# A change to a kernel

A Trainium2 kernel in Tile. Each change is traced through the code before it is run; then its result is given, and at the end why.

## The inputs

From the reference program:

~~~python
D_MODEL = 1024
BATCH = 1
SEQ = 256
DEPTH = 2
GRID_W = 64
EPS = 1e-6
NA_HEADS = 8
NA_HEAD_DIM = 64
NA_WIN_R = 8
NA_WIN_C = 16
NA_QCOLS = 16
NA_KCOLS = 2 * NA_WIN_C
GLA_HEADS = 4
GLA_DK = 64
GLA_DV = 128
GLA_GATE_RANK = 16
GLA_GATE_TAU = 16.0
GLA_CHUNK = 64
MLA_HEADS = 4
MLA_Q_RANK = 256
MLA_KV_RANK = 256
MLA_NOPE = 128
MLA_ROPE = 64
MLA_V = 128
MLA_QBLOCK = 128
ROPE_THETA = 10000.0
D_FF = 2816
N_BRANCH = 3
NA_W = NA_HEADS * NA_HEAD_DIM
GLA_QK_W = GLA_HEADS * GLA_DK
GLA_V_W = GLA_HEADS * GLA_DV
MLA_QK_HEAD = MLA_NOPE + MLA_ROPE
MLA_V_W = MLA_HEADS * MLA_V
IN_SPLITS = (NA_W, NA_W, NA_W,
             GLA_QK_W, GLA_QK_W, GLA_V_W, GLA_V_W, GLA_GATE_RANK, GLA_GATE_RANK,
             MLA_Q_RANK, MLA_KV_RANK, MLA_ROPE,
             N_BRANCH * D_MODEL)
D_IN = 6752
HEAD_DIM = 64
D_MIX = D_MODEL
FOX_HEADS = D_MIX // (4 * HEAD_DIM)
FOX_WIDTH = FOX_HEADS * HEAD_DIM
CONV_CH = D_MIX // 4
CONV_TAPS = 31
NSA_HEADS = D_MIX // (2 * HEAD_DIM)
def setup_inputs(seed=0):
    out = dict(first_inputs(seed))
    for name, value in second_inputs(seed + 1).items():
        if name != "x":
            out[name + "_2"] = value
    return out
def setup_inputs(seed=0):
    import zlib
    import numpy as np
    out = dict(_drawn_inputs(seed))
    spreads = {}
    factors = {'na_q_norm': 7.321,
     'na_k_norm': 7.357,
     'na_rpb': 3.915,
     'gla_gf_bias': 3.577,
     'gla_gb_bias': 3.606,
     'mla_cq_norm': 8.0,
     'mla_ckv_norm': 8.0,
     'mla_q_norm': 8.0,
     'mla_k_norm': 8.0,
     'norm_g_2': 6.583,
     'conv_b_2': 6.529,
     'conv_ln_g_2': 8.0,
     'conv_ln_b_2': 8.0,
     'cmp_pe_k_2': 8.0,
     'cmp_pe_v_2': 4.428,
     'final_g_2': 7.493,
     'gla_gb_up': 2.815}
    for name, (base, spread) in spreads.items():
        noise = np.random.default_rng([zlib.crc32(name.encode()), seed]).standard_normal(out[name].shape)
        drawn = base * np.exp(spread * noise) if base else spread * noise
        out[name] = jnp.asarray(drawn.astype(out[name].dtype))
    for name, factor in factors.items():
        out[name] = (out[name] * factor).astype(out[name].dtype)
    return out
~~~

## The kernel

This version passes the check below. Parts that the changes do not touch are left out, as marked.

~~~python
from contextlib import ExitStack
import numpy as np
import concourse.bass as bass
import concourse.tile as tile
from concourse import mybir
from concourse.masks import make_identity
F32 = mybir.dt.float32
F32R = mybir.dt.float32r
BF16 = mybir.dt.bfloat16
U32 = mybir.dt.uint32
AF = mybir.ActivationFunctionType
OP = mybir.AluOpType
AX = mybir.AxisListType
P = 128
T = 256
D = 1024
KD = 8
FF = 2816
NF = 22
W2CUT = ((0, 7), (7, 7), (14, 8))
EPS = 1e-6
NEG = -1e30
SPARE = 128
STREAM, LOAD = ((0, 0),), ((16, 112), (80, 112))
BIG = 3e38
UNITS = "a0 a1 a2 a3 f0 b0 f1 b1 b2 b3".split()
class Pack:
    def __init__(self):
        self.at, self.parts, self.n = {}, [], 0
    def add(self, name, a):
        a = np.asarray(a, np.float32).reshape(P, -1)
        self.at[name] = (self.n, self.n + a.shape[1])
        self.parts.append(a)
        self.n += a.shape[1]
    def array(self):
        return np.concatenate(self.parts, 1)
def chunks(v):
    return np.asarray(v).reshape(-1, P).T
def rows(v):
    v = np.asarray(v).reshape(1, -1)
    return np.broadcast_to(v, (P, v.shape[1]))
def constants():
    c = Pack()
    i = np.arange(P)
    same = (i[:, None] // 64) == (i[None, :] // 64)
# ... lines 46 to 57 left out
    def cs(half, theta, expo):
        inv = (theta ** (-expo)).astype(np.float32)
        ang = t.astype(np.float32)[:, None] * inv[None, :]
        ang = ang.astype(np.float64)
        f = lambda a: a.astype(np.float32).reshape(2, P, half).transpose(1, 0, 2)
        return f(np.cos(ang)), f(np.sin(ang))
# ... lines 64 to 71 left out
    e[:30] = np.tile(16 * np.arange(15) + 31, 2)
    at = lambda a: a.transpose(1, 0, 2).reshape(T, 16)[e]
# ... lines 74 to 82 left out
def constants_2():
    c = Pack()
    i, h, t = np.arange(P), np.arange(4), np.arange(T)
    bd = np.broadcast_to((i[:, None] // 32 == h)[:, :, None], (P, 4, 64))
    c.add("bd", np.where(bd, 1.0, 0.0))
    tri = np.stack([((tb * P + i)[:, None] <= t[None, :]) for tb in range(2)], 1)
    c.add("cumT", np.where(tri, -1.0, 0.0))
    return c.array()
def masks_u32():
    i = np.arange(P)
    same = (i[:, None] // 64) == (i[None, :] // 64)
    r, q = i[:, None], i[None, :]
    return np.concatenate([same & (r <= q), same & (r > q)], 1).astype(np.uint32)
def lay(I):
    I = {k: np.asarray(v) for k, v in I.items()}
    A = {}
# ... lines 99 to 107 left out
    def aform(w, per):
        n = w.shape[1]
        return w.reshape(KD // per, per, P, n).transpose(0, 2, 1, 3).reshape(KD // per, P, per * n)
    def bform(w, per):
        k, m = w.shape[0] // P, w.shape[1] // P
        return w.reshape(k, P, m // per, per, P).transpose(2, 1, 3, 0, 4).reshape(m // per, P, per * k * P)
    def quarters(w):
        return w.reshape(2, 4, P, 4, 2, P).transpose(0, 3, 2, 4, 1, 5).reshape(2, 4, P, 1024)
    mA, mM, uq, ukv, mG, mB, mO, p1, up, rpb = ([] for _ in range(10))
    for l in range(2):
# ... lines 118 to 134 left out
        p.add("naq", np.tile(I["na_q_norm"][l], 2))
        p.add("nak", np.tile(I["na_k_norm"][l], 2))
# ... lines 137 to 194 left out
def fl(a):
    n = len(a.shape)
    return a if n == 2 else a.rearrange("p a b -> p (a b)" if n == 3 else "p a b c -> p (a b c)")
def cut(a, n):
    return a.rearrange("p (n d) -> p n d", n=n)
def wide(a, n):
    return a.unsqueeze(2).broadcast_to([a.shape[0], a.shape[1], n])
def over(a, n):
    return a.unsqueeze(1).broadcast_to([a.shape[0], n, a.shape[1]])
def tok(tb):
    return slice(tb * P, (tb + 1) * P)
class Kernel:
    LOOK = 2
    def __init__(s, es, tc, i, names):
        s.tc, s.nc, s.i, s.names = tc, tc.nc, i, names
        s.V, s.A, s.G, s.T = tc.nc.vector, tc.nc.scalar, tc.nc.gpsimd, tc.nc.tensor
        s.cp = es.enter_context(tc.tile_pool(name="cp", bufs=1))
        s.wp = es.enter_context(tc.tile_pool(name="wp", bufs=2))
        s.kp = es.enter_context(tc.tile_pool(name="kp", bufs=2))
        s.pd = es.enter_context(tc.tile_pool(name="pd", bufs=3, space=bass.MemoryType.PSUM))
        s.pa = es.enter_context(tc.tile_pool(name="pa", bufs=5, space=bass.MemoryType.PSUM))
        s.tasks, s.now, s.todo, s.there = [], 0, [], set()
    def C(s, name, shape, dt=F32):
        return s.cp.tile(shape, dt, tag=name, name=name)
    def W(s, tag, shape, dt=F32, bufs=2):
        return s.kp.tile(shape, dt, tag=tag, name=tag, bufs=bufs)
    def K2(s, name, shape, dt=F32):
        return s.kp.tile(shape, dt, tag="k2", name=name, bufs=12)
    def B4(s, name, shape, dt=F32):
        return s.kp.tile(shape, dt, tag="b4", name=name, bufs=13)
    def M2(s, name, shape, dt=F32):
        return s.kp.tile(shape, dt, tag="m2", name=name, bufs=5)
    def D(s):
        return s.pd.tile([P, 512], F32, tag="d", name="pd")
    def S(s):
        return s.pa.tile([P, 512], F32, tag="a", name="pa")
    def Y(s):
        return s.B4("yh", [P, 4, T], F32R), s.B4("yl", [P, 4, T], F32R)
    def stream(s, slabs):
        s.slabs, s.loaded, s.ready, s.pos, s.nslab = slabs, [], [], 0, 0
    def fetch(s, between=(None,), q=None):
# ... lines 236 to 239 left out
        raw = s.wp.tile([P, 1024], F32, tag="raw", name="raw", bufs=5)
        w = cols // len(between)
        for j, f in enumerate(between):
            a = slice(j * w, (j + 1) * w)
            (q or s.nc.sync).dma_start(raw[:, a], src[:, a])
            if f:
                f()
        s.loaded.append((raw, cols, gain, places))
    def convert(s, n=1):
        if not s.loaded:
            return
        raw, cols, gain, places = s.loaded.pop(0)
        H, L = (s.wp.tile([P, 1024 + SPARE], F32R, tag=n, name=n, bufs=3)[:, o:o + 1024] for n, o in zip("HL", places[s.nslab % len(places)]))
# ... lines 253 to 255 left out
        def high(g, a):
            s.A.activation(H[:, a], raw[:, a], AF.Copy, **({} if g is None else {"scale": g}))
        def low(g, a):
            if g is None:
                s.V.tensor_tensor(L[:, a], raw[:, a], H[:, a].bitcast(F32), OP.subtract)
            else:
                s.V.scalar_tensor_tensor(L[:, a], raw[:, a], g, H[:, a].bitcast(F32), OP.mult, OP.subtract)
        parts = [(g, slice(j * w, (j + 1) * w)) for j, g in enumerate(gs)]
        if n > 1:
            s.todo += [lambda f=f, p=p: f(*p) for p in parts for f in (high, low)]
# ... lines 266 to 268 left out
    def flush(s):
        while s.todo:
            s.todo.pop(0)()
    def start(s, g, load):
# ... lines 273 to 288 left out
        def squares():
            q = [s.K2("sq", [P, 512]) for _ in range(4)]
            s.ss = s.W("ss", [P, 512], bufs=1)
            for j in range(4):
                s.A.activation(q[j], fl(s.xT[:, 2 * j:2 * j + 2]), AF.Square)
                yield 1
            for a, b in ((0, 1), (2, 3), (0, 2)):
                s.G.tensor_tensor(q[a], q[a], q[b], OP.add)
            s.G.tensor_tensor(s.ss[:, :T], q[0][:, :T], q[0][:, T:], OP.add)
        s.spawn(squares())
    def take(s, ahead=True):
        s.flush()
        r = s.ready.pop(0)
        if ahead:
            s.ahead()
        return r
    def ahead(s):
        s.fetch()
        s.convert()
    def spawn(s, gen, delay=2):
        t = [s.now + delay, gen]
        s.tasks.append(t)
        return t
    def tick(s):
        s.now += 1
        if s.todo:
            s.todo.pop(0)()
        for t in list(s.tasks):
            if t[0] <= s.now and t in s.tasks:
                s.step(t)
    def step(s, t):
        d = next(t[1], None)
        if d is None:
            s.tasks.remove(t)
        else:
            t[0] = s.now + d
    def begin(s, gen):
        t = s.spawn(gen)
        s.step(t)
        return t
    def until(s, *names):
        while not s.there.issuperset(names):
            yield 1
    def busy(s, ts):
        return any(t in s.tasks for t in ts)
    def need(s, ts):
        while s.busy(ts):
            s.tick()
    def mm3(s, out, lh, ll, rh, rl, start, stop):
        s.T.matmul(out, lh, rh, start=start, stop=False)
        s.T.matmul(out, lh, rl, start=False, stop=False)
        s.T.matmul(out, ll, rh, start=False, stop=stop)
    def split(s, h, l, src):
        s.A.activation(h, src, AF.Copy)
        s.V.tensor_tensor(l, src, h.bitcast(F32), OP.subtract)
    def rs(s, out, ss, n):
        s.G.tensor_scalar(out, ss, 1.0 / n, EPS, OP.mult, OP.add)
        s.G.tensor_tensor(out, out, s.mhalf[:, : out.shape[-1]], OP.pow)
    def trans(s, src, n, out=None):
        pt = s.S() if out is None else out
        for c in range(n):
            s.T.transpose(pt[:, tok(c)], src[:, tok(c)], s.ident)
        return pt
    def xn(s, k, g, sq=True):
        s.A.activation(s.xh[:, k], s.xT[:, k], AF.Copy, scale=g[:, k:k + 1])
        s.V.scalar_tensor_tensor(s.xl[:, k], s.xT[:, k], g[:, k:k + 1], s.xh[:, k].bitcast(F32), OP.mult, OP.subtract)
        if sq:
            s.xss(k)
    def xss(s, k):
        if k % 2 == 0:
            return
        if k == 1:
            s.ss = s.W("ss", [P, 512], bufs=1)
        q = s.ss if k == 1 else s.W("sq", [P, 512], bufs=1)
        s.A.activation(q, fl(s.xT[:, k - 1:k + 1]), AF.Square)
        if k > 1:
            s.G.tensor_tensor(s.ss, s.ss, q, OP.add)
        if k == 7:
            s.G.tensor_tensor(s.ss[:, :T], s.ss[:, :T], s.ss[:, T:], OP.add)
    def stats(s, delay=4):
        m, rb = s.m, s.rb = s.W("m", [P, 2]), s.W("rb", [P, T])
        def run():
            p = s.S()
            for tb in range(2):
                s.T.matmul(p[:, tb:tb + 1], s.ss[:, tok(tb)], s.ones[:, :1], start=True, stop=True)
            yield 1
            ms = s.W("ms", [P, 2])
# ... lines 376 to 384 left out
            for tb in range(2):
                s.T.matmul(p[:, tok(tb)], s.ones, dg[:, tb], start=True, stop=True)
            yield 1
            s.A.activation(rb, p[:, :T], AF.Copy)
# ... lines 389 to 391 left out
    def group(s, cols, per, evac):
        ps = [s.D(), s.D()]
        for k0 in range(0, KD, per):
            H, L = s.take()
            for tb in range(2):
                o, t = ps[tb][:, :cols], tok(tb)
                for kk in range(per):
                    k, c = k0 + kk, slice(kk * cols, (kk + 1) * cols)
                    s.T.matmul(o, s.xh[:, k, t], H[:, c], start=(k == 0), stop=False)
                    s.T.matmul(o, s.xh[:, k, t], L[:, c], start=False, stop=False)
# ... lines 402 to 407 left out
    def col(s, out, nk, xh, xl, slab=None, at=0):
        H, L = slab or s.take()
        for k in range(nk):
            a = slice((at * nk + k) * P, (at * nk + k + 1) * P)
            s.mm3(out, H[:, a], L[:, a], xh(k), xl(k), k == 0, k == nk - 1)
            if k % 4 == 3:
                s.tick()
# ... lines 415 to 431 left out
        ps = [s.D(), s.D(), s.D(), s.S()]
# ... lines 433 to 454 left out
    def after(s, f, a, b):
        def run():
            yield 1
            f(a)
            f(b)
        s.begin(run())
    def ffn(s, nextg, delay=5, late=True, early=4):
# ... lines 462 to 465 left out
        def gated(f, p):
            while s.busy([s.stat]) or s.now < s.gate:
                yield 1
            s.gate = s.now + 2
            t = s.K2("t256", [P, T])
            s.V.tensor_tensor(t, p[:, :T], s.rb, OP.mult)
            u = s.K2("u256", [P, T])
            s.A.activation(u, t, AF.Silu)
            yield 1
            w = s.K2("w256", [P, T])
            s.V.tensor_tensor(w, p[:, T:], u, OP.mult)
            yield from s.split_late(gh[f // 4][:, f % 4], gl[f // 4][:, f % 4], w)
        for f in range(NF):
            s.begin(gated(f, s.col2(late and f == 0, s.S() if f < early else None)))
        for m in range(KD):
            p = s.D()
            for k0, n in W2CUT:
                H, L = s.take()
                for kk in range(n):
                    k, a = k0 + kk, slice(kk * P, (kk + 1) * P)
                    s.mm3(p[:, :T], H[:, a], L[:, a], gh[k // 4][:, k % 4], gl[k // 4][:, k % 4], k == 0, k == NF - 1)
                    if kk in (3, n - 1):
# ... lines 488 to 514 left out
    def na_k(s, l):
        gk = s.W("nag", [P, 1])
        s.V.tensor_scalar(gk, s.p1("naq"), s.p1("nak"), 0.125, OP.mult, OP.mult)
        def g(tb, pt):
            if tb:
                s.V.tensor_scalar(s.kT[:, :, tok(tb)], pt, gk, None, OP.mult)
            else:
                s.A.activation(s.kT[:, :, tok(tb)], pt, AF.Copy, scale=gk)
        return s.group(512, 2, s.na_norm(g))
    def na_q(s, l):
        s.na_qT = s.B4("na_qT", [P, 4, T])
        def g(tb, pt):
            s.A.activation(s.na_qT[:, :, tok(tb)], pt, AF.Copy)
        return s.group(512, 2, s.na_norm(g))
    def scaled(s, dst, name):
        def ev(ps):
            for tb in range(2):
                s.A.activation(dst[:, tb], ps[tb], AF.Copy, scale=s.m[:, tb:tb + 1])
                yield 2
            s.there.add(name)
        return ev
    def na_bias(s, l, pair):
        bias = s.W("nab", [P, 768]).rearrange("p (h r c) -> p h r c", h=2, r=6)
        s.nc.gpsimd.dma_start(bias.rearrange("p h r c -> p (h r c)"), s.i["rpb"][l, pair])
        for h in range(2):
            s.G.tensor_tensor(bias[:, h], bias[:, h], over(s.c("window"), 6), OP.add)
        return bias
    def heads_t(s, Ps):
        pts = []
        for h in range(2):
            pt = s.S()
            for kb in range(2):
                for tb in range(2):
                    s.T.transpose(pt[:, tok(2 * kb + tb)], Ps[tb][:, h, tok(kb)], s.ident)
            pts.append(pt)
        return pts
    def evac_t(s, pts, w=512, long=False):
        if long:
            b = s.B4("ptl", [P, 2, 512])
            ts = [b[:, 0], b[:, 1]]
        else:
            ts = [s.K2("pt", [P, 512]) for _ in range(2)]
        s.A.activation(ts[0][:, :w], pts[0][:, :w], AF.Copy)
        s.V.tensor_copy(ts[1][:, :w], pts[1][:, :w])
        return ts
    def scores(s, q, k, ws=(T, T), start=True):
        ps = [s.S(), s.S()]
        out = [[ps[h][:, tb * ws[0]:tb * ws[0] + ws[tb]] for h in range(2)] for tb in range(2)]
        for tb in range(2):
            for h in range(2):
                r = slice(h * 64, (h + 1) * 64)
                s.T.matmul(out[tb][h], q[r, tok(tb)], k[r, :ws[tb]], start=start or tb == 0, stop=start)
        return ps, out
    def na_pair(s, l, pair, bias, y):
        ps = s.scores(s.na_qT[:, pair], s.kT[:, pair])[1]
# ... lines 570 to 574 left out
        PT = s.evac_t(pts)
# ... lines 576 to 583 left out
    def weights(s, ps, ws, bias, gates=None, act=False):
        es, scs, st = [], [], s.W("st", [P, 8], bufs=5)
        for tb in range(2):
# ... lines 587 to 592 left out
        for tb in range(2):
# ... lines 594 to 601 left out
    def normalise(s, es, st, ws, gates=None, act=False):
        s.V.reciprocal(st[:, 4:8], st[:, 4:8])
        if gates is not None:
            s.V.tensor_tensor(cut(st[:, 4:8], 2), cut(st[:, 4:8], 2), gates, OP.mult)
        yield 1
        for tb in range(2):
            for h in range(2):
                e, r = es[tb][:, h, :ws[tb]], st[:, 4 + 2 * tb + h:5 + 2 * tb + h]
                if act or h == 0:
                    s.A.activation(e, e, AF.Copy, scale=r)
                else:
                    s.V.tensor_scalar(e, e, r, None, OP.mult)
    def plain_weights(s, ps):
        es, st = [], s.W("st", [P, 8], bufs=5)
        for h in range(2):
            s.V.tensor_reduce(cut(st[:, :4], 2)[:, :, h], cut(ps[h], 2), AX.X, OP.max, negate=True)
        yield 1
        for tb in range(2):
            e = s.K2("pe", [P, 2, T])
            for h in range(2):
                j = 2 * tb + h
                s.A.activation(e[:, h], cut(ps[h], 2)[:, tb], AF.Exp, bias=st[:, j:j + 1], accum_out=st[:, 4 + j:5 + j])
            es.append(e)
        yield 3
        yield from s.normalise(es, st, (T, T))
        return es
    def mla_c(s, l):
        s.cTh, s.cTl = s.B4("cTh", [P, 4, T], F32R), s.B4("cTl", [P, 4, T], F32R)
        def ev(ps):
            z, sq = ([s.K2(a, [P, 512]) for _ in range(2)] for a in ("z", "sq"))
            ss, r = s.W("ss16", [P, 16]), s.W("r16", [P, 16])
            for tb in range(2):
                s.A.activation(z[tb], ps[tb], AF.Copy, scale=s.m[:, tb:tb + 1])
                for j in range(2):
                    a = slice(j * T, (j + 1) * T)
                    s.A.activation(sq[tb][:, a], z[tb][:, a], AF.Square, accum_out=ss[:, 2 * tb + j:2 * tb + j + 1])
                yield 2
            s.rs(r[:, :4], ss[:, :4], T)
            yield 1
            for tb in range(2):
                s.V.tensor_tensor(cut(z[tb], 2), cut(z[tb], 2), wide(r[:, 2 * tb:2 * tb + 2], T), OP.mult)
            yield 1
            pt = [s.trans(z[tb], 4) for tb in range(2)]
            yield 3
            for tb in range(2):
                s.split(s.cTh[:, :, tok(tb)], s.cTl[:, :, tok(tb)], cut(pt[tb], 4))
        return s.group(512, 2, ev)
    def misc(s, l):
        p = s.D()
        s.col(p[:, :T], KD, lambda k: s.xh[:, k], lambda k: s.xl[:, k])
        s.misc_sb = s.W("misc", [P, T], bufs=1)
        s.V.tensor_tensor(s.misc_sb, p[:, :T], s.rb, OP.mult)
    def rope(s, e, out, x, n, C, Sn, tb):
        t, u = s.K2("rot", [P, 4, 64]), s.K2("rot2", [P, 4, 64])
        e.tensor_tensor(t[:, :n], x, over(C[:, tb], n), OP.mult)
        e.tensor_tensor(u[:, :n, 0:32], x[:, :, 32:64], over(Sn[:, tb, 0:32], n), OP.mult)
        e.tensor_tensor(u[:, :n, 32:64], x[:, :, 0:32], over(Sn[:, tb, 32:64], n), OP.mult)
        e.tensor_tensor(out, t[:, :n], u[:, :n], OP.add)
    def mla_tables(s, l):
        co, si = cut(s.c("cos1"), 2), cut(s.c("sin1"), 2)
        sc = 192.0 ** -0.5
        s.tab = {}
        for nm in ("k", "q"):
            g = s.p1("m%sr" % nm)
            if nm == "k":
                g2 = s.W("mkr2", [P, 64], bufs=1)
                s.G.tensor_scalar(g2, g, sc, None, OP.mult)
                g = g2
            C, Sn = s.W("tabC" + nm, [P, 2, 64], bufs=1), s.W("tabS" + nm, [P, 2, 64], bufs=1)
            lo, hi = slice(0, 32), slice(32, 64)
            s.G.tensor_tensor(C[:, :, lo], co, over(g[:, lo], 2), OP.mult)
            s.G.tensor_tensor(C[:, :, hi], co, over(g[:, hi], 2), OP.mult)
            s.G.tensor_tensor(Sn[:, :, lo], si, over(g[:, hi], 2), OP.mult)
            s.G.tensor_scalar(Sn[:, :, lo], Sn[:, :, lo], -1.0, None, OP.mult)
            s.G.tensor_tensor(Sn[:, :, hi], si, over(g[:, lo], 2), OP.mult)
            s.tab[nm] = (C, Sn)
        s.mgk = s.W("mgk", [P, 1])
        s.V.tensor_scalar(s.mgk, s.p1("mq"), s.p1("mk"), sc, OP.mult, OP.mult)
    def mla_kr(s, l):
        s.mla_tables(l)
        s.krs, s.kro = s.W("krs", [P, 2]), s.W("kro", [P, 2, 64], bufs=1)
        pk = s.S()
        for tb in range(2):
            s.T.transpose(pk[:, tb * 64:(tb + 1) * 64], s.misc_sb[64:128, tok(tb)], s.ident[64:128, 64:128])
        yield 2
        kr = s.W("kr", [P, 2, 64], bufs=1)
        s.A.activation(fl(kr), pk[:, :P], AF.Copy)
        for tb in range(2):
            sr = s.K2("sr", [P, 64])
            s.A.activation(sr, kr[:, tb], AF.Square, accum_out=s.krs[:, tb:tb + 1])
            s.rope(s.G, s.kro[:, tb:tb + 1], kr[:, tb:tb + 1], 1, *s.tab["k"], tb)
    def mla_up(s, l):
        s.qnT, s.knT = s.B4("qnT", [P, 4, T]), s.B4("knT", [P, 4, T])
        s.qrT = s.M2("qrT", [P, 2, T])
        s.mla_v = s.B4("mla_v", [P, 2, 512])
        r = []
        def up(ps, n, k0):
            H, L = s.take()
            for tb in range(2):
                for k in range(2):
                    c = slice(k * n, (k + 1) * n)
                    s.T.matmul(ps[tb], s.cTh[:, k0 + k, tok(tb)], H[:, c], start=(k == 0), stop=False)
                    s.T.matmul(ps[tb], s.cTh[:, k0 + k, tok(tb)], L[:, c], start=False, stop=False)
                    s.T.matmul(ps[tb], s.cTl[:, k0 + k, tok(tb)], H[:, c], start=False, stop=(k == 1))
                s.tick()
        def r_ev(pr):
            s.A.activation(fl(zr), pr, AF.Copy)
            yield 5
            s.A.activation(fl(sr), fl(zr), AF.Square)
        def q_ev(tb, pn):
            z, sq = s.K2("z", [P, 4, P]), s.K2("sq", [P, 4, P])
            s.A.activation(fl(z), pn, AF.Copy)
            yield 2
            s.A.activation(sq, z, AF.Square)
            yield 2
            ss, r4 = s.W("ss8", [P, 8], bufs=4), s.W("r4", [P, 4], bufs=4)
            s.V.tensor_reduce(ss[:, :4], sq, AX.X, OP.add)
            s.V.tensor_reduce(ss[:, 4:], cut(sr[:, tb], 4), AX.X, OP.add)
            s.V.tensor_tensor(ss[:, :4], ss[:, :4], ss[:, 4:], OP.add)
            s.rs(r4, ss[:, :4], 192)
            z4 = cut(zr[:, tb], 4)
            yield 2
            s.V.tensor_tensor(z4, z4, wide(r4, 64), OP.mult)
            ro = z4
            s.rope(s.V, ro, z4, 4, *s.tab["q"], tb)
            s.V.tensor_tensor(z, z, wide(r4, P), OP.mult)
            yield 5
            pt, pu = s.trans(fl(z), 4), s.trans(fl(ro), 2)
            yield 2
            s.A.activation(s.qnT[:, :, tok(tb)], cut(pt, 4), AF.Copy)
            s.A.activation(s.qrT[:, :, tok(tb)], cut(pu[:, :T], 2), AF.Copy)
        def k_ev(tb, pn):
            z, sq = s.K2("z", [P, 4, P]), s.K2("sq", [P, 4, P])
            s.A.activation(fl(z), pn, AF.Copy)
            yield 3
            s.A.activation(sq, z, AF.Square)
            yield 4
            ss, r4 = s.W("ss8", [P, 8], bufs=4), s.W("r4", [P, 4], bufs=4)
            s.V.tensor_reduce(ss[:, :4], sq, AX.X, OP.add)
            s.V.tensor_scalar(ss[:, :4], ss[:, :4], s.krs[:, tb:tb + 1], None, OP.add)
            s.rs(r4, ss[:, :4], 192)
            ro = s.K2("ro", [P, 4, 64])
            s.G.tensor_tensor(ro, s.kro[:, tb:tb + 1].broadcast_to([P, 4, 64]), wide(r4, 64), OP.mult)
            yield 3
            s.V.tensor_tensor(z, z, wide(r4, P), OP.mult)
            yield 1
            pt, pu = s.trans(fl(z), 4), s.trans(fl(ro), 2)
            yield 3
            s.A.activation(s.knT[:, :, tok(tb)], cut(pt, 4), AF.Copy, scale=s.mgk)
            p3 = cut(pu[:, :T], 2)
            s.V.tensor_copy(s.rT[:, :, tok(tb)], p3)
        zr, sr = s.K2("zr", [P, 2, T]), s.K2("sr", [P, 2, T])
        pr = s.D()
        up([pr[:, :T], pr[:, T:]], 256, 0)
        s.begin(r_ev(pr))
        ps = [s.D(), s.D()]
        up(ps, 512, 0)
        for tb in range(2):
            r.append(s.begin(q_ev(tb, ps[tb])))
        ps = [s.D(), s.D()]
        up(ps, 512, 2)
        for tb in range(2):
            s.V.tensor_copy(s.mla_v[:, tb], ps[tb])
        ps = [s.D(), s.D()]
        up(ps, 512, 2)
        for tb in range(2):
            r.append(s.begin(k_ev(tb, ps[tb])))
        return r
    def mla_pair(s, l, pair, y):
        ps, out = s.scores(s.qrT[:, pair], s.rT[:, pair], start=False)
        for h in range(2):
            hd = 2 * pair + h
            for tb in range(2):
                s.T.matmul(out[tb][h], s.qnT[:, hd, tok(tb)], s.knT[:, hd], start=False, stop=(tb == 1))
        yield 2
        Ps = yield from s.plain_weights(ps)
        yield 2
        pts = s.heads_t(Ps)
        yield 4
        PT = s.evac_t(pts)
        yield 1
        o = s.S()
        for h in range(2):
            for kb in range(2):
                s.T.matmul(o[:, h * T:(h + 1) * T], s.mla_v[:, kb, tok(2 * pair + h)], PT[h][:, kb * T:(kb + 1) * T], start=(kb == 0), stop=(kb == 1))
        yield 2
        a = slice(2 * pair, 2 * pair + 2)
        s.split(fl(y[0][:, a]), fl(y[1][:, a]), o)
    def gla_qk(s, l):
        s.qd, s.kd = s.B4("qd", [P, 2, 4, 2, 64]), s.B4("kd", [P, 2, 4, 2, 64])
        m8 = s.W("m8", [P, 2])
        s.V.tensor_scalar(m8, s.m, 0.125, None, OP.mult)
        def qk(ps):
            for tb in range(2):
                q = ps[tb].rearrange("p (a h d) -> p a h d", a=2, h=4).unsqueeze(3).broadcast_to([P, 2, 4, 2, 64])
                s.A.activation(s.qd[:, tb], q[:, 0], AF.Copy, scale=m8[:, tb:tb + 1])
                s.V.tensor_scalar(s.kd[:, tb], q[:, 1], s.m[:, tb:tb + 1], None, OP.mult)
                yield 2
        s.group(512, 2, qk)
    def gla_vr(s, l):
        s.gv, s.sg = s.B4("gv", [P, 2, 512]), s.B4("sg", [P, 2, 512])
        def r(ps):
            z, h = ([s.K2(a, [P, 512]) for _ in range(2)] for a in ("z", "th"))
            for tb in range(2):
                s.A.activation(z[tb], ps[tb], AF.Copy, scale=s.m[:, tb:tb + 1])
                yield 2
            for tb in range(2):
                s.A.activation(h[tb], z[tb], AF.Tanh, scale=0.5)
            yield 2
            for tb in range(2):
                s.V.scalar_tensor_tensor(s.sg[:, tb], h[tb], 1.0, z[tb], OP.add, OP.mult)
        s.group(512, 2, s.scaled(s.gv, "gv"))
        return s.group(512, 2, r)
    def gla_decay(s, l):
        g = s.gdec = s.B4("g", [P, 2, 4, 2, 64])
        gf = g.rearrange("p b h r d -> p b (h r d)")
        ps = [s.S(), s.S()]
        for tb in range(2):
            s.T.matmul(ps[tb], s.misc_sb[:, tok(tb)], s.big[:, :512], start=True, stop=True)
        yield 1
        u, a = ([s.K2(n, [P, 512]) for _ in range(2)] for n in ("u", "a"))
        for tb in range(2):
            s.V.tensor_tensor(u[tb], ps[tb], s.big[:, 512:], OP.add)
            yield 3
            s.V.scalar_tensor_tensor(a[tb], u[tb], -1.0, u[tb], OP.mult, OP.min)
            yield 1
        for tb in range(2):
            s.A.activation(a[tb], a[tb], AF.Exp)
            yield 2
        for tb in range(2):
            s.A.activation(a[tb], a[tb], AF.Ln, bias=s.one)
            yield 2
        for tb in range(2):
            s.V.scalar_tensor_tensor(gf[:, tb], u[tb], 0.0, a[tb], OP.min, OP.subtract)
    def gla(s, l, y, group):
        g = s.gdec
        qe, ke = s.B4("qe", [P, 2, 4, P]), s.B4("ke", [P, 2, 4, P])
        kend = s.B4("kend", [P, 2, 4, 2, 64])
        dec = s.W("dec", [P, 4, 4], bufs=1)
        def decays(tb):
            pb, pe = s.S(), s.S()
            for h in range(4):
                s.T.matmul(pb[0:64, tok(h)], g[:, tb, h, 0], s.c("cumf"), start=True, stop=True)
                s.T.matmul(pb[64:128, tok(h)], g[:, tb, h, 1], s.c("cumb"), start=True, stop=True)
            pe4 = pe.rearrange("p (h r d) -> p h r d", h=4, r=2)
            s.T.matmul(pe4[:, :, 0], s.c("aftf"), g[:, tb, :, 0], start=True, stop=True)
            s.T.matmul(pe4[:, :, 1], s.c("aftb"), g[:, tb, :, 1], start=True, stop=True)
            yield 2
            E, En, ec = (s.K2(n, [P, 512]) for n in ("E", "En", "ec"))
            s.A.activation(E, pb, AF.Exp)
            s.A.activation(En, pb, AF.Exp, scale=-1.0)
            s.A.activation(ec, pe, AF.Exp)
            Et = E.rearrange("p (h c t) -> p h c t", h=4, c=2)
            s.V.tensor_copy(dec[0:64, :, 2 * tb:2 * tb + 2], Et[0:64, :, :, 63])
            s.V.tensor_copy(dec[64:128, :, 2 * tb:2 * tb + 2], Et[64:128, :, :, 0])
            fr = lambda t: t[:, tb].rearrange("p h r d -> p (h r d)")
            s.G.tensor_tensor(fr(kend), fr(s.kd), ec, OP.mult)
            pq, pk = s.trans(fr(s.qd), 4), s.trans(fr(s.kd), 4)
            yield 3
            s.V.tensor_tensor(fl(qe[:, tb]), pq, E, OP.mult)
            s.V.tensor_tensor(fl(ke[:, tb]), pk, En, OP.mult)
        d = []
        for tb in range(2):
            d.append(s.begin(decays(tb)))
            yield 4
        while s.busy(d):
            yield 2
        st = [s.B4("gst", [P, 2, 4, P]) for _ in range(2)]
        S = lambda h: st[h // 2][:, h % 2]
        for x in st:
            s.G.memset(x[0:64, :, 0], 0.0)
            s.G.memset(x[64:128, :, 3], 0.0)
        f, b = slice(0, 64), slice(64, 128)
        def states(hp):
            U = [s.S(), s.S()]
            for h in range(2):
                for c in range(4):
                    half, tb, hh = c % 2, c // 2, 2 * hp + h
                    r = (f, b)[half]
                    s.T.matmul(U[half][:, tok(h * 2 + tb)], kend[r, tb, hh].rearrange("p r d -> p (r d)"), s.gv[r, tb, tok(hh)], start=True, stop=True)
            yield 2
            for h in range(2):
                u = lambda c, r: U[c % 2][r, tok(h * 2 + c // 2)]
                X = S(2 * hp + h)
                dc = lambda r, c: dec[r, 2 * hp + h, c:c + 1]
                s.A.activation(X[f, 1], u(0, f), AF.Copy)
                s.A.activation(X[b, 2], u(3, b), AF.Copy)
                for c in (1, 2):
                    s.V.scalar_tensor_tensor(X[f, c + 1], X[f, c], dc(f, c), u(c, f), OP.mult, OP.add)
                for c in (2, 1):
                    s.V.scalar_tensor_tensor(X[b, c - 1], X[b, c], dc(b, c), u(c, b), OP.mult, OP.add)
        def intra(tb):
            pf, pb = s.S(), s.S()
            for h in range(4):
                s.T.matmul(pf[:, tok(h)], ke[f, tb, h], qe[f, tb, h], start=True, stop=True)
                s.T.matmul(pb[:, tok(h)], ke[b, tb, h], qe[b, tb, h], start=True, stop=True)
            yield 2
            s.V.copy_predicated(s.at[:, tb], over(s.msk[:, :P], 4), cut(pf, 4))
            s.V.copy_predicated(s.at[:, tb], over(s.msk[:, P:], 4), cut(pb, 4))
        d = []
        for x in (states(0), intra(0), states(1), intra(1)):
            d.append(s.begin(x))
            yield 2
        while s.busy(d):
            yield 2
        def result(tb):
            o = s.S()
            for h in range(4):
                s.T.matmul(o[:, tok(h)], s.at[:, tb, h], s.gv[:, tb, tok(h)], start=(h == 0), stop=False)
            for h in range(4):
                for half in range(2):
                    r = (f, b)[half]
                    s.T.matmul(o[r, tok(h)], qe[:, tb, h, r], S(h)[:, 2 * tb + half], start=False, stop=(h == 3))
            yield 2
            sq, t, n = (s.K2(a, [P, 512]) for a in ("sq", "t", "n"))
            s.A.activation(sq, o, AF.Square)
            s.V.tensor_tensor(t, o, s.sg[:, tb], OP.mult)
            yield 2
            ss, r4 = s.W("ss8", [P, 8], bufs=4), s.W("r4", [P, 4], bufs=4)
            s.V.tensor_reduce(ss[:, :4], cut(sq, 4), AX.X, OP.add)
            s.rs(r4, ss[:, :4], 128)
            yield 2
            s.V.tensor_tensor(cut(n, 4), cut(t, 4), wide(r4, P), OP.mult)
            yield 4
            pt = s.trans(n, 4)
            yield 2
            s.split(y[0][:, :, tok(tb)], y[1][:, :, tok(tb)], cut(pt, 4))
        for tb in range(2):
            group.append(s.begin(result(tb)))
            yield 2
    def gates(s):
        p = s.col2()
        h = s.M2("gate", [P, 512])
        z = s.K2("z", [P, 512])
        s.V.tensor_tensor(cut(z, 2), cut(p, 2), over(s.rb, 2), OP.mult)
        s.A.activation(h, z, AF.Tanh, scale=0.5)
        return h
    def branch(s, b, y, tasks):
        for half in range(2):
            gs = [s.gates(), s.gates()]
            s.need(tasks)
            for c2 in range(2):
                p, w = s.D(), s.take()
                for c in range(2):
                    s.col(p[:, c * T:(c + 1) * T], 4, lambda k: y[0][:, k], lambda k: y[1][:, k], w, c)
                mx = s.mixed[half][:, c2 * 512:(c2 + 1) * 512]
                if b == 0:
                    s.V.scalar_tensor_tensor(mx, gs[c2], 1.0, p, OP.add, OP.mult)
                    continue
                t = s.K2("t", [P, 512])
                s.V.scalar_tensor_tensor(t, gs[c2], 1.0, p, OP.add, OP.mult)
                if b == 1:
                    s.G.tensor_tensor(mx, mx, t, OP.add)
                else:
                    s.V.tensor_tensor(mx, mx, t, OP.add)
                    a = slice(2 * c2, 2 * c2 + 2)
                    s.begin(s.split_late(fl(s.mh[half][:, a]), fl(s.ml[half][:, a]), mx))
    def split_late(s, h, l, src):
        yield 1
        s.A.activation(h, src, AF.Copy)
        yield 1
        s.V.tensor_tensor(l, src, h.bitcast(F32), OP.subtract)
    def mix(s, l, nextg):
        s.big = s.W("big", [P, 1024], bufs=1)
        s.nc.gpsimd.dma_start(s.big, s.i["up"][l])
        s.stats()
        tc_ = s.mla_c(l)
        s.misc(l)
        tk = s.spawn(s.mla_kr(l))
        s.na_v = s.B4("na_v", [P, 2, 512])
        s.group(512, 2, s.scaled(s.na_v, "na_v"))
        s.need([tc_, tk])
        up = s.mla_up(l)
        t_g = s.spawn(s.gla_decay(l), 4)
        y_mla, y_na, y_gla = [], [], []
        g_mla, g_na, g_gla = [], [], []
        ready = []
        def launch():
            while s.busy(up):
                yield 2
            yield 2
            y_mla.extend(s.Y())
            for p in range(2):
                g_mla.append(s.begin(s.mla_pair(l, p, y_mla)))
                yield 5
            while "na" not in ready or s.busy(na):
                yield 2
            y_na.extend(s.Y())
            b = s.na_bias(l, 0)
            for p in range(4):
                g_na.append(s.begin(s.na_pair(l, p, b, y_na)))
                if p < 3:
                    b = s.na_bias(l, p + 1)
                yield 4
            while "g" not in ready or s.busy([t_g, t_r]):
                yield 2
            yield 3
            y_gla.extend(s.Y())
            for d in s.gla(l, y_gla, g_gla):
                yield d
        lt = s.spawn(launch())
        na = [s.na_k(l)]
        s.gla_qk(l)
        na.append(s.na_q(l))
        ready.append("na")
        t_r = s.gla_vr(l)
        ready.append("g")
        s.mixed = [s.B4("mixed", [P, 1024]) for _ in range(2)]
        s.branch(0, y_mla, g_mla)
        s.branch(1, y_na, g_na)
        s.mh = [s.B4("mh", [P, 4, T], F32R) for _ in range(2)]
        s.ml = [s.B4("ml", [P, 4, T], F32R) for _ in range(2)]
        s.branch(2, y_gla, Live(lambda: [lt] + g_gla))
        s.out_proj(0.5, nextg, 0)
    def silu2(s, out, name):
        p = s.col2()
        z, h = s.K2("z", [P, 512]), s.K2("th", [P, 512])
        def run():
            s.V.tensor_tensor(cut(z, 2), cut(p, 2), over(s.rb, 2), OP.mult)
            s.A.activation(h, z, AF.Tanh, scale=0.5)
            yield 4
            s.V.scalar_tensor_tensor(out, h, 1.0, z, OP.add, OP.mult)
            s.there.add(name)
        s.there.discard(name)
        return s.begin(run())
    def glu(s, l):
        pa, pb = s.col2(True), s.col2()
        z, h, a = (s.K2(n, [P, 512]) for n in ("z", "th", "a"))
        s.cwh = s.W("cwh", [P, 62], bufs=1)
        s.G.tensor_scalar(s.cwh, s.p2("cw"), 0.5, None, OP.mult)
        def run():
            s.V.tensor_tensor(cut(z, 2), cut(pb, 2), over(s.rb, 2), OP.mult)
            s.A.activation(h, z, AF.Tanh, scale=0.5)
            s.V.tensor_tensor(cut(a, 2), cut(pa, 2), over(s.rb, 2), OP.mult)
            s.V.scalar_tensor_tensor(s.ypad[:, :, 30:], cut(h, 2), 1.0, cut(a, 2), OP.add, OP.mult)
            yield 1
        s.spawn(run(), 1)
# ... lines 1039 to 1051 left out
        for tb in range(2):
# ... lines 1053 to 1059 left out
        for tb in range(2):
# ... lines 1061 to 1065 left out
        for tb in range(2):
# ... lines 1067 to 1069 left out
        for tb in range(2):
# ... lines 1071 to 1081 left out
    def conv_out(s, l):
        p, w = s.D(), s.take()
        for c in range(2):
            s.col(p[:, c * T:(c + 1) * T], 2, lambda k: s.cvh[:, k], lambda k: s.cvl[:, k], w, c)
        s.tick()
        y = s.K2("z", [P, 512])
        s.V.scalar_tensor_tensor(y, p, 0.25, fl(s.cg), OP.mult, OP.mult)
        return s.begin(s.split_late(fl(s.mh[1][:, 2:4]), fl(s.ml[1][:, 2:4]), y))
    def rope2(s, x, n, co, si, w=P):
        t, u = s.W("r2t", [P, 8, 16]), s.W("r2u", [P, 8, 16])
        b = lambda a: over(a[:w], n)
        s.G.tensor_tensor(t[:w, :n], x[:, :, 0:16], b(co), OP.mult)
        s.G.tensor_tensor(u[:w, :n, 0:8], x[:, :, 8:16], b(si[:, 0:8]), OP.mult)
        s.G.tensor_tensor(u[:w, :n, 8:16], x[:, :, 0:8], b(si[:, 8:16]), OP.mult)
        s.G.tensor_tensor(x[:, :, 0:16], t[:w, :n], u[:w, :n], OP.add)
    def cs2(s, tb):
        return tuple(s.c(a)[:, tb * 16:(tb + 1) * 16] for a in ("cos2", "sin2"))
# ... lines 1099 to 1136 left out
        def ev(ps):
            q = [s.K2("nq", [P, 8, 64]) for _ in range(2)]
            for tb in range(2):
                s.A.activation(fl(q[tb]), ps[tb], AF.Copy, scale=m8[:, tb:tb + 1])
                s.rope2(q[tb], 8, *s.cs2(tb))
                yield 1
            yield 2
            pt = [s.trans(fl(q[tb]), 4) for tb in range(2)]
            yield 1
            for tb in range(2):
                s.A.activation(s.nqT[:, :, tok(tb)], cut(pt[tb], 4), AF.Copy)
        return s.group(512, 2, ev)
    def cmp_in(s, l):
# ... lines 1150 to 1155 left out
        def run():
            while s.busy([s.stat]):
                yield 1
            for g in range(2):
                r = slice(g * 64, (g + 1) * 64)
                for h in range(2):
                    a = slice(16 * h, 16 * h + 240)
                    s.V.tensor_tensor(b[h * 64:(h + 1) * 64, :, g * 240:(g + 1) * 240], p[r, :, a], over(s.rb[r, a], 2), OP.mult)
                    yield 1
        return s.begin(run())
    def cmp_load(s, l):
        s.cwt = []
        for j in range(8):
            s.cwt.append(s.B4("cwt", [P, 4, T]))
            s.nc.sync.dma_start(s.cwt[j].rearrange("p a t -> p (a t)"), s.i["cw"][l, j])
            yield 1 + j % 2
    def cmp_hidden(s, l):
        raw, hid = s.cwt, []
# ... lines 1174 to 1186 left out
        for j in range(2):
            for c in range(2):
                s.T.matmul(p[:, (2 * j + c) * 64:(2 * j + c + 1) * 64], hid[j][:, tok(c)], s.c("fold"), start=True, stop=True)
        yield 2
        hT = s.W("hT", [P, 2, 2, 64], bufs=1)
        s.A.activation(hT.rearrange("p j c n -> p (j c n)"), p[:, :256], AF.Gelu_apprx_tanh)
        yield 3
        w2 = cut(s.big[:, :256], 2)
        hg = hT[:, 1, :, 0:30].rearrange("p c (g n) -> p c g n", g=2)
        for c in range(2):
# ... lines 1197 to 1212 left out
        for g in range(2):
            s.V.tensor_tensor(s.vbd[:, g], over(o[:, g * 64:(g + 1) * 64], 4), cut(s.big[:, 256:512], 4), OP.mult)
        yield 3
        o = s.S()
# ... lines 1217 to 1222 left out
    def cmp_heads(s, tb):
        ps = s.S()
        for pair in range(4):
            s.T.matmul(ps[:, pair * 64:(pair + 1) * 64], s.nqT[:, pair, tok(tb)], s.kcz[:, pair // 2], start=True, stop=True)
        yield 2
        c = lambda nm: over(cut(s.c(nm), 2)[:, tb], 8)
# ... lines 1229 to 1246 left out
    def fox_qk(s, l):
        s.fqT = s.M2("fqT", [P, 2, T])
        p = s.col2()
        s.V.scalar_tensor_tensor(s.fqT, cut(p, 2), 0.125, over(s.rb, 2), OP.mult, OP.mult)
        s.V.tensor_tensor(s.rT, cut(s.col2(), 2), over(s.rb, 2), OP.mult)
    def fox_bias(s, l):
        cum = cut(s.big[:, 512:], 2)
        s.fb0, s.fb1 = s.W("nab", [P, 768])[:, :512].rearrange("p (h t) -> p h t", h=4), s.B4("fb1", [P, 4, T])
        pq = s.S()
        s.T.matmul(pq[:, 0:4], cum[:, 0, 0:P], s.lf[:, 0], start=True, stop=True)
        s.T.matmul(pq[:, 4:8], cum[:, 0, P:T], s.lf[:, 0], start=True, stop=False)
        s.T.matmul(pq[:, 4:8], cum[:, 1, P:T], s.lf[:, 1], start=False, stop=True)
        lb = s.B4("lb", [P, 2, 4, P])
        s.G.tensor_copy(lb, s.lf.unsqueeze(3).broadcast_to([P, 2, 4, P]))
# ... lines 1261 to 1263 left out
        for hp in range(2):
            pc = s.S()
            for h in range(2):
                hh, o = 2 * hp + h, h * T
                s.T.matmul(pc[:, o:o + T], lb[:, 0, hh], cum[:, 0], start=True, stop=False)
                s.T.matmul(pc[:, o + P:o + T], lb[:, 1, hh], cum[:, 1, P:T], start=False, stop=True)
            yield 2
            for h in range(2):
# ... lines 1272 to 1274 left out
    def causal_t(s, es):
        pts = []
        for h in range(2):
            pt = s.S()
            s.T.transpose(pt[:, 0:P], es[0][:, h, 0:P], s.ident)
            s.T.transpose(pt[:, P:T], es[1][:, h, 0:P], s.ident)
            s.T.transpose(pt[:, T:T + P], es[1][:, h, P:T], s.ident)
            pts.append(pt)
        return pts
    def fox_pair(s, l, pair):
        ws = (P, T)
        ps = s.scores(s.fqT[:, pair], s.rT[:, pair], ws)[1]
        yield 1
        es = yield from s.weights(ps, ws, lambda tb, h: (s.fb1 if tb else s.fb0)[:, 2 * pair + h], act=True)
        yield 2
        pts = s.causal_t(es)
# ... lines 1291 to 1303 left out
    def nsa_pair(s, l, pair, br, kept):
        g, ws = pair // 2, (P, T)
        ps = s.scores(s.nqT[:, pair], s.kT[:, 2 * br + g], ws)[1]
        yield 2
        gates = s.gs.rearrange("p b (h n) -> p b h n", n=3)[:, :, 2 * pair:2 * pair + 2, 1 + br]
        es = yield from s.weights(ps, ws, lambda tb, h: s.c("causal")[:, P - tb * P:], gates, True)
        yield 1
        pts = s.causal_t(es)
# ... lines 1312 to 1320 left out
        a = (pair % 2) * P
        s.T.matmul(y[:, :T], s.vbd[:, g].rearrange("p h d -> p (h d)")[:, a:a + P], s.pcT[:, g], start=True, stop=False)
        for b in range(2):
            ts = kept.pop((pair, b))
# ... lines 1325 to 1332 left out
    def hybrid(s, l, nextg):
        s.big = s.W("big", [P, 1024], bufs=1)
        s.nc.gpsimd.dma_start(s.big, s.i["w2"][l])
        s.stats(5)
        s.pc, ready, kept, units = [], [], {}, {}
# ... lines 1338 to 1348 left out
        def launch():
            while s.busy([t_k]):
                yield 1
            b = s.begin(s.fox_bias(l))
            while s.busy([t_q]):
                yield 1
            for u in UNITS:
                pair = int(u[1])
                while u[0] == "f" and ("fox" not in ready or s.busy([b])):
                    yield 1
                units[u] = s.begin(s.fox_pair(l, pair) if u[0] == "f" else s.nsa_pair(l, pair, "ab".index(u[0]), kept))
                yield 3
        def compressed():
            while s.busy([t_q, t_c]):
                yield 1
            for tb in range(2):
                s.pc.append(s.begin(s.cmp_heads(tb)))
                yield 3
# ... lines 1367 to 1380 left out
        def done(*us):
            while not all(u in units for u in us) or s.busy([units[u] for u in us]):
                s.tick()
# ... lines 1384 to 1403 left out
        def turn(*ks):
            for k in ks:
                for tb in range(2):
                    s.T.transpose(r[2 * (k // 4) + tb][:, tok(k % 4)], s.xg[k // 4][:, k % 4, tok(tb)], s.ident)
        p = [s.D(), s.S()]
        def total(j, a):
            for tb in range(2):
                s.T.matmul(p[tb][:, :1], a[:, tok(tb)], s.ones[:, :1], start=(j == 0), stop=(j == 3))
# ... lines 1412 to 1419 left out
        for tb in range(2):
# ... lines 1421 to 1431 left out
    def __init__(s, f):
        s.f = f
    def __iter__(s):
        return iter(s.f())
def setup(s):
# ... lines 1437 to 1446 left out
    for _ in range(10):
        s.T.matmul(p[:, :P], s.ones, s.ones, start=True, stop=True)
    s.mhalf = s.C("mhalf", [P, 16])
    nc.gpsimd.memset(s.mhalf, -0.5)
# ... lines 1451 to 1457 left out
    s.at = s.zero[:, :1024].rearrange("p (b h t) -> p b h t", b=2, h=4)
# ... lines 1459 to 1465 left out
def setup_2(s):
    s.ypad, s.hTd = cut(s.zero[:, :572], 2), s.zero[:, 572:].rearrange("p (c g h n) -> p c g h n", c=2, g=2, h=4)
    s.nc.gpsimd.memset(s.zero, 0.0)
def emit(tc, i, out, names):
    with ExitStack() as es:
# ... lines 1471 to 1473 left out
        def col(b, l, n):
            a, e = names["_p%d" % (b + 1)][n]
            return prm[b][l][:, a:e]
        def load(b, l, q=s.nc.gpsimd):
            n = "p%d" % (b + 1)
            prm[b][l] = s.W("prm", [P, max(i["p1"].shape[2], i["p2"].shape[2])])[:, :i[n].shape[2]]
            q.dma_start(prm[b][l], i[n][l])
        slabs = []
        add = lambda src, cols, gain=None, places=LOAD: slabs.append((src, cols, gain, places))
        def ffn_slabs(j):
            for f in range(2 * NF):
                add(i["f13"][j, f], 1024)
            for m in range(KD):
                for k, n in W2CUT:
                    add(i["f2"][j, m][:, k * P:(k + n) * P], n * P)
        for l in range(2):
# ... lines 1490 to 1501 left out
            for b in range(3):
                G = lambda h: [add(i["mG"][l, (2, 0, 1)[b], 4 * h + j], 1024) for j in range(4)]
# ... lines 1504 to 1511 left out
        for l in range(2):
            B = lambda a, b: [add(i["hB"][l, j], 1024) for j in range(a, b)]
# ... lines 1514 to 1517 left out
            A = lambda g: [add(i["hA"][l, g, j], 1024, None, STREAM) for j in range(4)]
# ... lines 1519 to 1552 left out
OUT = (T, D)
def final(r):
    return r.reshape(1, T, D)
def kernel(**inputs):
    import concourse.bacc as bacc
    from concourse.bass_utils import run_bass_kernel_spmd
    A = lay(inputs)
    names = {k: v for k, v in A.items() if k[0] == "_"}
    A = {k: v for k, v in A.items() if k[0] != "_"}
    nc = bacc.Bacc("TRN2", target_bir_lowering=False, num_devices=1)
    dram = lambda n, shape, dt, kind: nc.dram_tensor(n, shape, dt, kind=kind).ap()
# ... lines 1564 to 1570 left out
~~~

## The check

Each version is built for the chip and then run in the instruction-level simulator with its race detector on. The run must end, and the outputs must be finite and agree with the reference within bounds. A version can fail by a data race, a semaphore race, a deadlock, NaN or inf, wrong values, a read of memory that it has not written, or a refusal by the build. The simulator fills memory that was never written with NaN and refuses most reads of bytes that still belong to an earlier tile. Tile gives a tile its slot at its first write; tiles of one tag take their slots in the order in which the code first writes them, while other ready work may be reordered; a deadlock over slots is found when the kernel is built.

## Change 1, to the kernel above

~~~diff
--- before.py
+++ after.py
@@ -816,12 +816,16 @@
         g = s.gdec = s.B4("g", [P, 2, 4, 2, 64])
         gf = g.rearrange("p b h r d -> p b (h r d)")
         ps = [s.S(), s.S()]
-        for tb in range(2):
-            s.T.matmul(ps[tb], s.misc_sb[:, tok(tb)], s.big[:, :512], start=True, stop=True)
+        hrd = lambda a: a.rearrange("p (h r d) -> p h r d", h=4, r=2)
+        for tb in range(2):
+            for r in range(2):
+                k = slice(32 * r, 32 * r + 32)
+                s.T.matmul(cut(ps[r][:, tb * T:(tb + 1) * T], 4), s.misc_sb[k, tok(tb)], hrd(s.big[k, :512])[:, :, r], start=True, stop=True)
         yield 1
         u, a = ([s.K2(n, [P, 512]) for _ in range(2)] for n in ("u", "a"))
         for tb in range(2):
-            s.V.tensor_tensor(u[tb], ps[tb], s.big[:, 512:], OP.add)
+            for r in range(2):
+                s.V.tensor_tensor(hrd(u[tb])[:, :, r], cut(ps[r][:, tb * T:(tb + 1) * T], 4), hrd(s.big[:, 512:])[:, :, r], OP.add)
             yield 3
             s.V.scalar_tensor_tensor(a[tb], u[tb], -1.0, u[tb], OP.mult, OP.min)
             yield 1
~~~

### Trace

1. The only hunk is in `gla_decay`. It adds the view `hrd` (512 columns as h=4, r=2, d=64). Two K=128, N=512 matmuls become four K=32, N=256 matmuls over partitions 32r to 32r+31 of `misc_sb` and `big`. Bank `ps[r]` now holds direction r for both token blocks, where `ps[tb]` held one block with both directions. The bias add becomes two strided `tensor_tensor` per tb, writing halves of `u[tb]` (tag k2). No pool, tag or buffer count changes.

2. Shapes, first trip (tb=0, r=0): the stationary operand `misc_sb[0:32, 0:128]` gives K=32, M=128. The moving operand `hrd(s.big[0:32, :512])[:, :, 0]` is [32,4,64], at columns h*128+d. The output `cut(ps[0][:, 0:256], 4)` is [128,4,64]. Last trip (tb=1, r=1): `misc_sb[32:64, 128:256]`, moving columns h*128+64+d, output `ps[1][:, 256:512]`. Both operands start at the same partition, 0 or 32, which are legal row tile starts. Each output stays in one 2 KiB bank: 256 fp32 are 1024 bytes.

3. Do two row tiles meet in one PSUM bank? The Trainium skill's PSUM page says that writes from different row tiles into one bank × quadrant can collide, and queue order alone does not cure that. The four writes go to ps[0], ps[1], ps[0], ps[1]: rows 0-31 write only `ps[0]`, rows 32-63 only `ps[1]`. Two live `s.S()` tiles have separate banks. Indexing the bank by r closes the suspicion.

4. Four `start=True` matmuls, two per bank: the second clears the written bits over the whole bank, the first one's half included. Does that destroy data? The PSUM page says bits are cleared and bytes kept. Each matmul is a complete group, and nothing accumulates onto the earlier half, so both halves survive.

5. Slots: first writes are still `ps[0]` then `ps[1]`, the old order. Tag k2 is first written u[0], a[0], u[1], a[1], also as before, because both r passes write the same `u[tb]`. The first add for tb=0 now needs banks of both directions, but all four matmuls are issued before `yield 1` and depend on none of the adds. No cycle arises.

6. Vector reads: for tb=0, `cut(ps[0][:, 0:256], 4)` and `cut(ps[1][:, 0:256], 4)`; for tb=1, columns 256:512. The matmuls into those banks are earlier in program order and Tile tracks the dependency per bank, so engine overlap in a bank is serialised. Each add has one PSUM input and one SBUF input, which is within the one-PSUM-tensor limit.

7. Coverage of `u[tb]`: r=0 fills h*128+0..63, r=1 fills h*128+64..127. Over h=0..3 that is all 512 columns before `scalar_tensor_tensor` reads them. The bias view uses the same h,r,d order, and `gf` is `(h r d)` too. No unwritten byte is read, and output positions match the old product.

8. Values: the old sum ran over all 128 rows. The new one equals it only if the r=0 columns of `big` are nonzero just within rows 0-31 and the r=1 columns just within rows 32-63. Rows 64-127 hold the rope part, per `s.misc_sb[64:128, tok(tb)]` in `mla_kr`, so the two rank-16 gates fit below row 64. Whether the second gate begins at row 16 or row 32 is set in `lay`, whose lines are left out. If it were 16, direction 1 would lose its projection and give wrong values. The printed lines neither show that placement nor contradict 32; the slice of 32 rows for rank 16 fits padded gates, while zero rows add nothing.

9. Writers: `misc` writes `misc_sb` on all 128 partitions with one `tensor_tensor` before `t_g` is spawned, and the DMA at the top of `mix` fills all of `big`. Partitions 32-63 are therefore written under the same names. The neighbouring TensorE work writes other pool tiles, and a slot taken over from another tile waits for that tile's release.

10. Weighing: the riskiest machine access is the pair of row tiles running side by side, and `ps[r]` keeps them in separate banks. Shapes, coverage and slot order hold. The remaining doubt is the unseen row placement of the second gate, which would show as wrong values. The forecast is a pass.

Verdict before the run: it passes the check (chance of passing: 76 in 100).

### Result

The version deadlocked.

~~~text
DeadlockException: Deadlock detected!
Tile pa_2954 (needed by I-2955, InstMatmult from kernel.py::350) is waiting for a slot of tag 'a' of pool 'pa' (bufs=5); all of that tag's slots are held by pa_2900, pa_2901, pa_2941, pa_2946, pa_2949.
Tile raw_3121 (needed by I-3122, InstDMACopy from kernel.py::244) is waiting for a slot of tag 'raw' (without tag= or offset=, a tile's tag is its name) of pool 'wp' (bufs=5); all of that tag's slots are held by raw_2930, raw_2995, raw_3022, raw_3058, raw_3085.
If the tiles on a line above must be live at the same time, raise bufs= for their tag or give some of them another tag.
  line 1570, in kernel: with tile.TileContext(nc) as tc:
~~~

## Trying a fix

All five slots of tag `a` are taken when `pa_2954` needs one at line 350, the transpose in `trans`. The numbers fit two unevacuated `q_ev` calls: `pa_2941`, 4 transposes, `pa_2946`, 2 transposes, `pa_2949`, 4 transposes, `pa_2954`. `pa_2900` and `pa_2901` fit the `ps` pair in `gla_decay`. With q_ev begun at tick t, `gla_decay` starts at t+8 and adds tb=0 at t+9. Both `q_ev` transpose at t+11, but tb=1 is added at t+13. Before, the tb=0 add freed `ps[0]`, so 1+4 = 5. With banks by direction, each tb=0 add leaves half a bank unread, so 2+4 = 6. A later operation in engine order likely keeps the tb=1 add from running first; `raw_3121` then likely follows. The repair must read both banks before t+11. Moving the tb=1 adds before `yield 3` does this without merging row tiles into one bank or adding a PSUM buffer.

~~~diff
--- before.py
+++ after.py
@@ -827,4 +827,5 @@
             for r in range(2):
                 s.V.tensor_tensor(hrd(u[tb])[:, :, r], cut(ps[r][:, tb * T:(tb + 1) * T], 4), hrd(s.big[:, 512:])[:, :, r], OP.add)
+        for tb in range(2):
             yield 3
             s.V.scalar_tensor_tensor(a[tb], u[tb], -1.0, u[tb], OP.mult, OP.min)
~~~

All four adds now precede the `q_ev` transposes in code, so both `ps` banks can be released and only four slots of tag `a` are wanted there. The new cost is `u[1]` taking a `k2` slot about four ticks earlier; the visible tiles stay below 12, though `na_norm` is left out. The deadlock may also have hidden wrong values, should the second gate's rows in `lay` not begin at 32. Those two doubts leave a pass likely. Chance of passing: 80 in 100.

The patched version passed the check.

The pass confirms that releasing both banks before the `q_ev` transposes is enough here. The try said that the repair must read both banks before t+11; by its own count that is too strict, since one bank fully read by then leaves 1+4 = 5. The patch cures the fault for the check; it was not run on a chip. It adds no dependency and keeps the row tiles, giving up only the spacing between the two blocks' adds. What held the `tb=1` adds back, how `raw_3121` came to wait, and the demand of `na_norm` on `k2` stay guesses, which the message and the printed lines do not settle. The printed code shows no second place to mend.

## Why change 1 failed

A PSUM slot is free only after the last access to its tile, here the last read, and tasks interleaved in the code can ask for that slot before the read. Where the slots held and those newly wanted exceed `bufs=5` and the releasing reads come later in the code, the schedule works only if those reads can be moved ahead of the request. Here the slots came to six, and the build found no such order. Before the change, `ps[tb]` had a single add, so the first bank was released before the two `q_ev` tasks asked for theirs, and the count fitted with nothing to spare. What protected these lines was that `ps[0]` had its last read in the `tb=0` add. The change kept the order of the adds but moved that last read to `tb=1`.

On a chip. The build stops while the instructions are being ordered, so no program exists and nothing reaches a chip.

The trace in hindsight. Step 5 went wrong. It quoted the first writes, then stated "No cycle arises" because the matmuls come before `yield 1` and depend on none of the adds. That checks how the two banks are obtained and not how long they are held. It noticed that the first add needs both banks but did not ask when bank 0 gets its last read, which moved to the `tb=1` add, four ticks later.

The printed code had the rest: `bufs=5` on `pa`, the delay 4 in `mix`, one `s.tick()` per `tb` in `up`, and the yields of `q_ev`. Step 9 dismissed neighbouring TensorE work with "a slot taken over from another tile waits for that tile's release"; that wait was the hazard itself. Step 10 carried the error on: it named the row placement in `lay` as the remaining doubt and forecast a pass, with the slots still uncounted.

The doubt in step 8 is closed for these inputs: the patched version uses the same 32-row slices and passed. The bank and bit arguments of steps 3 and 4 stand.

To carry over. When a change regroups what is stored in PSUM tiles, find each tile's new last reader, and count in ticks which other tasks take slots of the same tag between its first write and that read.
